# A change to a kernel

A Trainium2 kernel in Tile for eight cores. Each change is traced through the code before it is run; then its result is given, and at the end why.

## The inputs

From the reference program:

~~~python
D_MODEL = 1024
BATCH = 1
SEQ = 2048
DEPTH = 2
N_META = 16
BLOCK = 128
META_PAD = BLOCK - N_META
HEAD_DIM = 64
ROPE_THETA = 10000.0
NORM_EPS = 1e-6
NEG_INF = -1e30
SWA_HEADS = D_MODEL // (2 * HEAD_DIM)
SWA_KV_HEADS = SWA_HEADS // 4
SWA_GROUP = SWA_HEADS // SWA_KV_HEADS
SWA_WINDOW = 128
SWA_WIDTH = SWA_HEADS * HEAD_DIM
SWA_KV_WIDTH = SWA_KV_HEADS * HEAD_DIM
CONV_CHANNELS = D_MODEL // 2
CONV_WIDTH = 31
CONV_LN_EPS = 1e-5
SB_HEADS = D_MODEL // HEAD_DIM
SB_WIDTH = SB_HEADS * HEAD_DIM
AB_SPLITS = (SWA_WIDTH, SWA_KV_WIDTH, SWA_KV_WIDTH, SWA_WIDTH, 2 * CONV_CHANNELS, CONV_CHANNELS)
AB_IN = sum(AB_SPLITS)
AB_MIX = SWA_WIDTH + CONV_CHANNELS
SB_SPLITS = (SB_WIDTH, SB_WIDTH, SB_WIDTH, SB_WIDTH)
SB_IN = sum(SB_SPLITS)
N_EVEN = (DEPTH + 1) // 2
N_ODD = DEPTH // 2
kernel_name = "hybrid_swa_conformer_stickbreaking_trunk"
_drawn_inputs = setup_float32
def setup_float32(seed: int = 0) -> dict:
    key = jax.random.key(0)
    ks = jax.random.split(key, 16)
    f32 = jnp.float32
    nrm = lambda k, s: jax.random.normal(k, s, dtype=f32)
    return {
        "x": nrm(ks[0], (BATCH, SEQ, D_MODEL)),
        "meta_tokens": nrm(ks[1], (N_META, D_MODEL)),
        "ab_pre_norm": 1.0 + 0.05 * nrm(ks[2], (N_EVEN, D_MODEL)),
        "ab_w_in": nrm(ks[3], (N_EVEN, D_MODEL, AB_IN)) * D_MODEL ** -0.5,
        "ab_sinks": nrm(ks[4], (N_EVEN, SWA_HEADS)),
        "ab_conv_w": nrm(ks[5], (N_EVEN, CONV_WIDTH, CONV_CHANNELS)) * CONV_WIDTH ** -0.5,
        "ab_conv_b": 0.02 * nrm(ks[6], (N_EVEN, CONV_CHANNELS)),
        "ab_conv_ln_g": 1.0 + 0.05 * nrm(ks[7], (N_EVEN, CONV_CHANNELS)),
        "ab_conv_ln_b": 0.02 * nrm(ks[8], (N_EVEN, CONV_CHANNELS)),
        "ab_w_pw2": nrm(ks[9], (N_EVEN, CONV_CHANNELS, CONV_CHANNELS)) * CONV_CHANNELS ** -0.5,
        "ab_w_out": nrm(ks[10], (N_EVEN, AB_MIX, D_MODEL)) * AB_MIX ** -0.5,
        "ab_post_norm": 1.0 + 0.05 * nrm(ks[11], (N_EVEN, D_MODEL)),
        "sb_pre_norm": 1.0 + 0.05 * nrm(ks[12], (N_ODD, D_MODEL)),
        "sb_w_in": nrm(ks[13], (N_ODD, D_MODEL, SB_IN)) * D_MODEL ** -0.5,
        "sb_w_out": nrm(ks[14], (N_ODD, SB_WIDTH, D_MODEL)) * SB_WIDTH ** -0.5,
        "sb_post_norm": 1.0 + 0.05 * nrm(ks[15], (N_ODD, D_MODEL)),
    }
def setup_float32(seed=0):
    import zlib
    import numpy as np
    out = dict(_drawn_inputs(seed))
    spreads = {}
    factors = {'ab_sinks': 8.0, 'ab_conv_ln_b': 3.337}
    for name, (base, spread) in spreads.items():
        noise = np.random.default_rng([zlib.crc32(name.encode()), seed]).standard_normal(out[name].shape)
        drawn = base * np.exp(spread * noise) if base else spread * noise
        out[name] = __import__('jax').numpy.asarray(drawn.astype(out[name].dtype))
    for name, factor in factors.items():
        out[name] = (out[name] * factor).astype(out[name].dtype)
    return out
def setup_inputs():
    return {k: jnp.asarray(v).astype(jnp.bfloat16) for k, v in setup_float32(0).items()}
~~~

## The kernel

This version passes the check below. Parts that the changes do not touch are left out, as marked.

~~~python
import numpy as np
import ml_dtypes
import concourse.bass as bass
import concourse.tile as tile
from concourse import mybir
from concourse.kernels.custom_comms.mesh import tile_mesh_allgather_device
from concourse.libnrt import PhysicalAddress
from concourse.replica_groups import get_dma_mask_from_physical, logical_to_physical_core_id
F32 = mybir.dt.float32
BF = mybir.dt.bfloat16
I32 = mybir.dt.int32
ACT = mybir.ActivationFunctionType
ALU = mybir.AluOpType
AX = mybir.AxisListType
GROUPS = [list(range(8))]
NEG = -1e30
def input_shard_spec():
    return {}
def _consts():
    bf = ml_dtypes.bfloat16
    half = 32
    inv = 10000.0 ** (-np.arange(half, dtype=np.float64) / half)
    rope = np.zeros((8, 128, 2, 400), np.float32)
    for r in range(8):
        pos = np.concatenate([16 + 256 * r - 128 + np.arange(384), np.arange(16)]).astype(np.float64)
        ang = inv[:, None] * pos[None, :]
        rope[r, :, 0] = np.tile(np.cos(ang), (4, 1))
        rope[r, :, 1] = np.tile(np.sin(ang), (4, 1))
    rot = np.zeros((128, 128), np.float32)
    for h in range(2):
        for i in range(32):
            rot[64 * h + i, 64 * h + 32 + i] = -1.0
            rot[64 * h + 32 + i, 64 * h + i] = 1.0
    qi = np.arange(128)[:, None]
    kj = np.arange(128)[None, :]
    m0 = np.zeros((8, 128, 2, 272), np.float32)
    m0[:, :, :, 16:144] = np.where(kj > qi, 0.0, NEG)[None, :, None]
    m0[:, :, :, 144:272] = np.where(kj <= qi, 0.0, NEG)[None, :, None]
    m0[0, :, 0, 16:144] = NEG
    mm = np.where(np.arange(16)[None, :] <= np.arange(16)[:, None], 0.0, NEG).astype(np.float32)
    pad = np.zeros((8, 128, 256), np.float32)
    for row in (0, 64):
        pad[0, row, 0:112] = -60000.0
        pad[0, row, 128:240] = -60000.0
    flag = np.zeros((8, 128, 2), np.float32)
    flag[1:, :, 0] = 1.0
# ... lines 47 to 57 stand in the diff
def _engines_from(arm, rank):
    phys = logical_to_physical_core_id(arm.logical - arm.logical % 8 + rank)
    return bin(get_dma_mask_from_physical(phys, arm.pa.phys)).count("1")
def kernel(tc, ins, outs):
    nc = tc.nc
    out = outs[0]
    C = _consts()
    cd = {k: nc.inline_tensor(v, name="k_" + k) for k, v in C.items()}
    pid = nc.partition_id()
    x = ins["x"]
# ... lines 68 to 73 stand in the diff
        wl1 = st.enter_context(tc.sbuf_pool(name="wl1", bufs=1))
        keep = st.enter_context(tc.sbuf_pool(name="keep", bufs=1))
        psA = st.enter_context(tc.psum_pool(name="psA", bufs=2))
        psB = st.enter_context(tc.psum_pool(name="psB", bufs=1))
        psT = st.enter_context(tc.psum_pool(name="psT", bufs=1))
        xin = keep.tile([128, 3, 1024], BF, name="xin")
        xm = keep.tile([16, 1024], BF, name="xm")
        hstart = (pid * 256 + 1920) % 2048
# ... lines 82 to 96 stand in the diff
        lw = contextlib.ExitStack()
        win = lw.enter_context(tc.sbuf_pool(name="win", bufs=1, side="right"))
        wq = win.tile([128, 8, 768], BF, name="wq")
# ... lines 100 to 138 stand in the diff
        nc.gpsimd.memset(mhalf[:], -0.5)
# ... lines 140 to 150 stand in the diff
        nc.vector.tensor_copy(vec[:, 0:8], vps[:, 0:8])
        GAB, CB, LG, LB, GSB = 0, 8, 12, 16, 20
        def rstd_of(dst, ss, n, p=128):
            t = keep.tile([128, 4], F32, name="rs_tmp", tag="rs_tmp", bufs=4)
            nc.vector.tensor_scalar(t[:p, :n], ss, 1.0 / 1024, 1e-6, ALU.mult, ALU.add)
            nc.gpsimd.tensor_tensor(dst, t[:p, :n], mhalf[:p, :n], ALU.pow)
        a0 = l0.enter_context(tc.sbuf_pool(name="a0", bufs=1))
        hnT = a0.tile([128, 8, 400], BF, name="hnT")
        sq = a0.tile([128, 1024], BF, name="sq")
        ss0 = a0.tile([128, 4], F32, name="ss0")
        rs0 = a0.tile([128, 4], F32, name="rs0")
        nc.vector.memset(ss0[:], 1.0)
        xt = [(xin[:, 1, :], 128, 128), (xin[:, 2, :], 128, 256), (xin[:, 0, :], 128, 0), (xm[:], 16, 384)]
        for i, (t, p, c0) in enumerate(xt):
            nc.scalar.activation(sq[:p, :], t, ACT.Square, accum_out=ss0[:p, i:i + 1])
            rstd_of(rs0[:p, i:i + 1], ss0[:p, i:i + 1], 1, p)
            xn = a0.tile([128, 1024], BF, name="xn", tag="xn", bufs=2)
            nc.vector.tensor_scalar(xn[:p, :], t, rs0[:p, i:i + 1], None, ALU.mult)
            tp = psA.tile([128, 8, 128], BF, name="tp", tag="a")
# ... lines 170 to 175 stand in the diff
        def proj(ps, w, col, t0, t1, rhs=hnT):
            for c in range(8):
                nc.tensor.matmul(ps, w(c, col), rhs[:, c, t0:t1], start=(c == 0), stop=(c == 7))
        def w_lin(t):
            return lambda c, col: t[:, c, col:col + 128]
        qT = a0.tile([128, 4, 272], BF, name="qT")
        kT = a0.tile([128, 2, 400], BF, name="kT")
        wkd = a0.tile([128, 8, 2, 2, 64], BF, name="wkd")
        nc.gpsimd.tensor_copy(wkd[:, :, :, 0, :], wq[:, :, 512:640].rearrange("p c (k d) -> p c k d", k=2))
        nc.vector.tensor_copy(wkd[:, :, :, 1, :], wq[:, :, 512:640].rearrange("p c (k d) -> p c k d", k=2))
        def rope_out(dst, ps, t0, t1, n):
# ... lines 187 to 193 stand in the diff
            nc.vector.tensor_tensor(t2_[:, :n], ps2[:, :n], rope[:, 1, t0:t1], ALU.mult)
            nc.vector.tensor_tensor(dst, t1_[:, :n], t2_[:, :n], ALU.add)
        v0 = a0.tile([128, 4, 128], BF, name="v0")
        ps = psA.tile([128, 512], F32, name="psv", tag="a")
        for t in range(4):
            p = 128 if t < 3 else 16
            for c in range(8):
                nc.tensor.matmul(ps[:p, 128 * t:128 * t + 128], hnT[:, c, 128 * t:128 * t + p], wq[:, c, 640:768], start=(c == 0), stop=(c == 7))
        nc.scalar.copy(v0[:, 0:3, :], ps[:, 0:384].rearrange("p (t d) -> p t d", t=3))
        nc.scalar.copy(v0[:16, 3, :], ps[:16, 384:512])
        for k in range(2):
            ps = psA.tile([128, 512], F32, name="psk", tag="a")
            proj(ps[:, :400], lambda c, kk: wkd[:, c, kk].rearrange("p a d -> p (a d)"), k, 0, 400)
            rope_out(kT[:, k, :], ps[:, :400], 0, 400, 400)
        ub = a0.tile([128, 4, 336], BF, name="ub")
        nc.vector.memset(ub[:, :, 286:316], 0.0)
        nc.vector.memset(ub[:, :, 332:336], 0.0)
        xs4 = a0.tile([128, 16, 330], BF, name="xs4")
        def f_q(i):
            ps = psA.tile([128, 512], F32, name="psq", tag="a")
            proj(ps[:, :272], w_lin(wq), 128 * i, 128, 400)
            rope_out(qT[:, i, :], ps[:, :272], 128, 400, 272)
        def f_glu(i):
            psb = psA.tile([128, 512], F32, name="psgb", tag="a")
            proj(psb[:, :302], w_lin(wglu), 512 + 128 * i, 98, 400)
            tb = a0.tile([128, 302], BF, name="tb", tag="tb", bufs=2)
            nc.scalar.activation(tb[:], psb[:, :302], ACT.Tanh, scale=0.5)
            psa = psA.tile([128, 512], F32, name="psga", tag="a")
            proj(psa[:, :302], w_lin(wglu), 128 * i, 98, 400)
            nc.vector.scalar_tensor_tensor(ub[:, i, 0:286], tb[:, 0:286], 1.0, psa[:, 0:286], ALU.add, ALU.mult)
            nc.vector.scalar_tensor_tensor(ub[:, i, 316:332], tb[:, 286:302], 1.0, psa[:, 286:302], ALU.add, ALU.mult)
            if i % 2 == 1:
# ... lines 226 to 235 stand in the diff
            ps = psA.tile([128, 512], F32, name="psg", tag="a")
            proj(ps[:, :272], w_lin(w), 128 * i, 128, 400)
            tg = a0.tile([128, 272], BF, name="tg", tag="tg", bufs=2)
            nc.scalar.activation(tg[:], ps[:, :272], ACT.Tanh, scale=0.5)
            nc.vector.scalar_tensor_tensor(g[:, i, :], tg[:], 1.0, ps[:, :272], ALU.add, ALU.mult)
        mixT = a0.tile([128, 8, 272], BF, name="mixT")
        nsink = cpool.tile([128, 8], F32, name="nsink")
        state = {}
        def at_a(i, qb):
            kv = i // 2
            np_ = 128 if qb < 2 else 16
            nk = 272 if qb < 2 else 16
            q0 = 128 * qb
            sc = psB.tile([128, 2, 512], F32, name="sc", tag="b2", bufs=2)
            for h in range(2):
                r = slice(64 * h, 64 * h + 64)
                nc.tensor.matmul(sc[:np_, h, 0:16], qT[r, i, q0:q0 + np_], kT[r, kv, 384:400], start=True, stop=(qb < 2), skip_group_check=True)
                if qb < 2:
# ... lines 254 to 262 stand in the diff
            ns = nsink[:np_, 2 * i:2 * i + 2]
            nc.vector.scalar_tensor_tensor(m_[:np_], nm[:np_], 0.125, ns, ALU.mult, ALU.min)
            p_ = a0.tile([128, 2, 272], BF, name="p_", tag="p_", bufs=3)
            rsum = a0.tile([128, 4], F32, name="rsum", tag="rsum", bufs=3)
            dsk = a0.tile([128, 2], F32, name="dsk", tag="dsk", bufs=3)
            nc.vector.tensor_tensor(dsk[:np_], m_[:np_], ns, ALU.subtract)
            for h in range(2):
                nc.scalar.activation(p_[:np_, h, 0:nk], sc[:np_, h, 0:nk], ACT.Exp, bias=m_[:np_, h:h + 1], scale=0.125, accum_out=rsum[:np_, h:h + 1])
            nc.scalar.activation(rsum[:np_, 2:4], dsk[:np_], ACT.Exp)
            nc.vector.tensor_tensor(dsk[:np_], rsum[:np_, 0:2], rsum[:np_, 2:4], ALU.add)
            rd = a0.tile([128, 2], F32, name="rd", tag="rd", bufs=3)
            nc.vector.reciprocal(rd[:np_], dsk[:np_])
            for h in range(2):
                nc.vector.tensor_scalar(p_[:np_, h, 0:nk], p_[:np_, h, 0:nk], rd[:np_, h:h + 1], None, ALU.mult)
            state[i, qb] = p_
        def at_b(i, qb):
            p_ = state[i, qb]
            np_ = 128 if qb < 2 else 16
            tp = psT.tile([128, 2, 3, 128], BF, name="tpp", tag="t")
            pT = a0.tile([128, 2, 3, 128], BF, name="pT", tag="pT", bufs=3)
# ... lines 283 to 290 stand in the diff
            state[i, qb] = pT
        def at_c(i, qb):
            pT = state.pop((i, qb))
            vr = slice(64 * (i // 2), 64 * (i // 2) + 64)
            np_ = 128 if qb < 2 else 16
            q0 = 128 * qb
            o = psB.tile([128, 512], F32, name="o0", tag="b")
            for h in range(2):
                r = slice(64 * h, 64 * h + 64)
                nc.tensor.matmul(o[r, 0:np_], v0[0:16, 3, vr], pT[:16, h, 0, :np_], start=True, stop=(qb == 2))
                if qb < 2:
                    nc.tensor.matmul(o[r, 0:128], v0[:, qb, vr], pT[:, h, 1, :], start=False, stop=False)
                    nc.tensor.matmul(o[r, 0:128], v0[:, qb + 1, vr], pT[:, h, 2, :], start=False, stop=True)
            nc.vector.scalar_tensor_tensor(mixT[:, i, q0:q0 + np_], o[:, 0:np_], 0.5, ga[:, i, q0:q0 + np_], ALU.mult, ALU.mult)
        yb = a0.tile([128, 4, 272], BF, name="yb")
        cws = a0.tile([128, 8, 16], F32, name="cws")
# ... lines 307 to 319 stand in the diff
            for q in range(8):
                for g in range(4):
                    nc.tensor.matmul(ps[32 * g:32 * g + 32, :302], cwd[:, 4 * i + g, q, :], xs4[:, 4 * i + g, 4 * q:4 * q + 302], start=(q == 0), stop=(q == 7), skip_group_check=True, tile_position=(0, 32 * g))
            nc.scalar.activation(yb[:, i, 0:256], ps[:, 0:256], ACT.Identity, bias=vec[:, CB + i:CB + i + 1])
            nc.scalar.activation(yb[:, i, 256:272], ps[:, 286:302], ACT.Identity, bias=vec[:, CB + i:CB + i + 1])
        units = [(i, qb) for i in range(4) for qb in (0, 1, 2)]
        F = lambda f, *a: (lambda: f(*a))
        fillers = [F(f_q, 1), F(f_glu, 0), F(f_glu, 1), F(f_gate, wga, ga, 0), F(f_q, 2), F(f_glu, 2), F(f_glu, 3), F(f_gate, wga, ga, 1), F(f_q, 3),
                   F(f_gate, wga, ga, 2), F(f_gate, wga, ga, 3), F(f_gate, wgb, gb, 0), F(f_conv, 0), F(f_gate, wgb, gb, 1), F(f_conv, 1),
# ... lines 329 to 334 stand in the diff
                f = next(fl, None)
                if f:
                    f()
        for n in range(len(units) + 2):
            if n < len(units):
                at_a(*units[n])
# ... lines 341 to 355 stand in the diff
        nc.sync.dma_start(out=w1[2][:], in_=w1d[:, :, 2048:3072])
        a0b = l0.enter_context(tc.sbuf_pool(name="a0b", bufs=1, side="right", reuse_waits="tile"))
        ys = {}
        def wout0(t, cs):
            p = 128 if t < 2 else 16
            if t not in ys:
                ys[t] = psB.tile([128, 2, 512], F32, name="y", tag="b2", bufs=2)
            for n in range(2):
                for c in cs:
                    nc.tensor.matmul(ys[t][:p, n, :], mixT[:, c, 128 * t:128 * t + p], wo0[:, c, 512 * n:512 * n + 512], start=(c == 0), stop=(c == 7), skip_group_check=True)
        mps = psA.tile([128, 512], F32, name="mps", tag="a")
        for i in range(4):
            nc.tensor.matmul(mps[:, :272], onesb[:], yb[:, i, :], start=(i == 0), stop=(i == 3))
# ... lines 369 to 372 left out
        nc.vector.tensor_tensor(xc[:], yb[:], mean[:].unsqueeze(1).to_broadcast([128, 4, 272]), ALU.subtract)
# ... lines 374 to 376 left out
        for t in range(3):
            p = 128 if t < 2 else 16
            for i in range(4):
                nc.tensor.matmul(vps2[:p, t:t + 1], sqc[:, i, 128 * t:128 * t + p], onesb[:, 0:1], start=(i == 0), stop=(i == 3))
# ... lines 381 to 383 left out
        nc.vector.tensor_scalar(var[:, 0:2], vps2[:, 0:2], 1.0 / 512, 1e-5, ALU.mult, ALU.add)
        nc.vector.tensor_scalar(var[:16, 2:3], vps2[:16, 2:3], 1.0 / 512, 1e-5, ALU.mult, ALU.add)
        rv = a0b.tile([128, 4], F32, name="rv")
        nc.gpsimd.tensor_tensor(rv[:, 0:3], var[:, 0:3], mhalf[:, 0:3], ALU.pow)
        rb = psA.tile([128, 512], F32, name="rb", tag="a")
        for t in range(3):
            p = 128 if t < 2 else 16
            dg = a0b.tile([128, 128], F32, name="dg", tag="dg", bufs=2)
            nc.vector.tensor_scalar(dg[:p, :p], identf[:p, :p], rv[:p, t:t + 1], None, ALU.mult)
            nc.tensor.matmul(rb[:, 128 * t:128 * t + p], onesf[:p, :], dg[:p, :p], start=True, stop=True)
        c2 = a0b.tile([128, 4, 272], BF, name="c2")
        nc.vector.tensor_tensor(xc[:], xc[:], rb[:, 0:272].unsqueeze(1).to_broadcast([128, 4, 272]), ALU.mult)
        for i in range(4):
            nc.vector.tensor_scalar(xc[:, i, :], xc[:, i, :], vec[:, LG + i:LG + i + 1], vec[:, LB + i:LB + i + 1], ALU.mult, ALU.add)
        for i in range(2):
            nc.scalar.activation(sqc[:, 2 * i:2 * i + 2], xc[:, 2 * i:2 * i + 2], ACT.Tanh, scale=0.5)
            nc.vector.scalar_tensor_tensor(c2[:, 2 * i:2 * i + 2], sqc[:, 2 * i:2 * i + 2], 1.0, xc[:, 2 * i:2 * i + 2], ALU.add, ALU.mult)
        for j in range(4):
            ps = psA.tile([128, 512], F32, name="psp", tag="a")
            for i in range(4):
                nc.tensor.matmul(ps[:, :272], wpw[:, i, 128 * j:128 * j + 128], c2[:, i, :], start=(i == 0), stop=(i == 3))
# ... lines 405 to 412 stand in the diff
            p = 128 if t < 2 else 16
            y = ys[t][:p].rearrange("p a b -> p (a b)")
            sqt = a0b.tile([128, 1024], BF, name="sqt", tag="sqt", bufs=2)
            nc.scalar.activation(sqt[:p], y, ACT.Square, accum_out=st1[:p, 4 * t:4 * t + 1])
            rstd_of(st1[:p, 4 * t + 1:4 * t + 2], st1[:p, 4 * t:4 * t + 1], 1, p)
        def n_b(t):
            p = 128 if t < 2 else 16
            y = ys[t][:p].rearrange("p a b -> p (a b)")
            yg = a0b.tile([128, 1024], F32, name="yg", tag="yg", bufs=2)
            nc.vector.scalar_tensor_tensor(yg[:p], y, st1[:p, 4 * t + 1:4 * t + 2], gpost[:p, 0, :], ALU.mult, ALU.mult)
            xs = xin[:, 1 + t, :] if t < 2 else xm[:]
            if t < 2:
                hd = h1[:, t, :]
            else:
                hm = a0b.tile([16, 1024], F32, name="hm")
                hd = hm[:]
            nc.vector.tensor_tensor(hd, yg[:p], xs, ALU.add)
            hds[t] = hd
            sqt = a0b.tile([128, 1024], BF, name="sqt", tag="sqt", bufs=2)
            nc.scalar.activation(sqt[:p], hd, ACT.Square, accum_out=st1[:p, 4 * t + 2:4 * t + 3])
            rstd_of(st1[:p, 4 * t + 3:4 * t + 4], st1[:p, 4 * t + 2:4 * t + 3], 1, p)
        def n_c(t):
            p = 128 if t < 2 else 16
            hn = a0b.tile([128, 1024], BF, name="hn", tag="hn", bufs=2)
            nc.scalar.activation(hn[:p], hds[t], ACT.Copy, scale=st1[:p, 4 * t + 3:4 * t + 4])
            tp = psT.tile([128, 8, 128], BF, name="tp1", tag="t")
            for c in range(8):
                nc.tensor.transpose(tp[:, c, :p], hn[:p, 128 * c:128 * c + 128], ident[:p, :p])
            nc.vector.tensor_tensor(h1nT[:, :, 128 * t:128 * t + p], tp[:, :, :p], vec[:, GSB:GSB + 8].unsqueeze(2).to_broadcast([128, 8, p]), ALU.mult)
# ... lines 442 to 452 stand in the diff
        n_c(2)
        nc.vector.tensor_scalar(mt[:, :, 112:128], h1nT[:, :, 256:272], flag[:, 1:2], None, ALU.mult)
        l0.close()
        wl3 = st.enter_context(tc.sbuf_pool(name="wl3", bufs=1))
        wg1 = wl3.tile([128, 8, 1024], BF, name="wg1")
        nc.sync.dma_start(out=wg1[:], in_=w1d[:, :, 3072:4096])
# ... lines 459 to 474 stand in the diff
        def kown(i, t):
            ps = psA.tile([128, 512], F32, name="psk1", tag="a")
            proj(ps[:, :128], w_lin(w1[1]), 128 * i, 128 * t, 128 * t + 128, h1nT)
            nc.scalar.copy(kT1[:, 1 + t, i, :], ps[:, :128])
        def qown(i):
            ps = psA.tile([128, 512], F32, name="psq1", tag="a")
            proj(ps[:, :256], w_lin(w1[0]), 128 * i, 0, 256, h1nT)
            nc.scalar.copy(qT1[:, i, :], ps[:, :256])
        def vown(t):
            for n in range(2):
                ps = psA.tile([128, 512], F32, name="psv1", tag="a")
                for c in range(8):
                    nc.tensor.matmul(ps[:], h1nT[:, c, 128 * t:128 * t + 128], w1[2][:, c, 512 * n:512 * n + 512], start=(c == 0), stop=(c == 7))
                nc.scalar.copy(v1[:, 1 + t, 512 * n:512 * n + 512], ps[:])
        def gproj(i):
            ps = psA.tile([128, 512], F32, name="psg1", tag="a")
            proj(ps[:, :256], w_lin(wg1), 128 * i, 0, 256, h1nT)
            sg = a1.tile([128, 256], BF, name="sg", tag="sg", bufs=2)
            nc.scalar.activation(sg[:], ps[:, :256], ACT.Sigmoid)
            nc.vector.tensor_tensor(gT1[:, i, :], sg[:], ps[:, :256], ALU.mult)
        def kmeta():
            ps = psA.tile([128, 512], F32, name="pskm", tag="a")
            for i in range(8):
                proj(ps[:, 16 * i:16 * i + 16], w_lin(w1[1]), 128 * i, 112, 128, mt)
# ... lines 499 to 510 stand in the diff
        def sb_a(g, qb):
            z = psB.tile([128, 4, 256], F32, name="z", tag="b2", bufs=2)
            for hh in range(4):
# ... lines 514 to 528 stand in the diff
        def sb_b(g, qb):
            a_ = avs[g, qb]
# ... lines 531 to 538 stand in the diff
        def sb_c(g, qb):
            aT = avs.pop((g, qb))
            o = psB.tile([128, 2, 128], F32, name="o1", tag="b")
            for ii in range(2):
                i = 2 * g + ii
                for hh in range(2):
                    r = slice(64 * hh, 64 * hh + 64)
                    for b in range(2):
                        nc.tensor.matmul(o[r, ii, :], v1[:, qb + b, 128 * i + 64 * hh:128 * i + 64 * hh + 64], aT[:, 2 * hh + ii, b, :], start=(b == 0), stop=(b == 1), skip_group_check=True)
            nc.vector.tensor_tensor(mix1[:, 2 * g:2 * g + 2, 128 * qb:128 * qb + 128], o[:], gT1[:, 2 * g:2 * g + 2, 128 * qb:128 * qb + 128], ALU.mult)
        with tc.collective(replica_groups=GROUPS, shared_outs=[kT1[:, 0], v1[:, 0]], sems=2, alternate_barrier_sems=True) as cc:
            def send_halo(sem, dst, src):
                for arm in tc.SwitchCoreId([POOL], n=128):
                    r = arm.logical % 8
                    if r < 7:
                        pa, mask = _peer(arm, r + 1)
                        cc.remote_dma(dst, src, remote_sem=sem, pid=pa.pnc, routing_id=pa.rid, dma_engine_mask=mask)
                    else:
                        cc.wait_entry_barrier(synchronizes=[dst])
                    if r > 0:
                        cc.wait_inc(sem, _engines_from(arm, r - 1), acquire=[dst])
            for i in range(8):
                kown(i, 1)
            send_halo(cc.sems[0], kT1[:, 0].rearrange("p i t -> p (i t)"), kT1[:, 2].rearrange("p i t -> p (i t)"))
            for i in range(8):
                qown(i)
# ... lines 565 to 573 stand in the diff
            y = psB.tile([128, 2, 512], F32, name="y1", tag="b2", bufs=2)
            for n in range(2):
                for c in range(8):
                    nc.tensor.matmul(y[:, n, :], mix1[:, c, 128 * t:128 * t + 128], wo1[:, c, 512 * n:512 * n + 512], start=(c == 0), stop=(c == 7))
            sqt = a1.tile([128, 1024], BF, name="sqt1", tag="sqt1", bufs=1)
            ssf = a1.tile([128, 2], F32, name="ssf", tag="ssf", bufs=2)
            yf = y[:].rearrange("p a b -> p (a b)")
            nc.scalar.activation(sqt[:], yf, ACT.Square, accum_out=ssf[:, 0:1])
            rstd_of(ssf[:, 1:2], ssf[:, 0:1], 1)
            yg = a1.tile([128, 1024], F32, name="yg1", tag="yg1", bufs=1)
            nc.vector.scalar_tensor_tensor(yg[:], yf, ssf[:, 1:2], gpost[:, 1, :], ALU.mult, ALU.mult)
# ... lines 585 to 625 stand in the diff
~~~

## The check

Each version is built for the chip and then run in the instruction-level simulator with its race detector on. The run must end, and the outputs must be finite and agree with the reference within bounds. A version can fail by a data race, a semaphore race, a deadlock, NaN or inf, wrong values, a read of memory that it has not written, or a refusal by the build. The simulator fills memory that was never written with NaN and refuses most reads of bytes that still belong to an earlier tile. Tile gives a tile its slot at its first write; tiles of one tag take their slots in the order in which the code first writes them, while other ready work may be reordered; a deadlock over slots is found when the kernel is built.

## Change 1, to the kernel above

~~~diff
--- before.py
+++ after.py
@@ -47,11 +47,13 @@
     flag[0, :, 1] = 1.0
     cmask = np.zeros((128, 32), np.float32)
     cmask[np.arange(128), np.arange(128) % 32] = 0.5
-    return dict(cmask=cmask.astype(bf),
-        ident=np.eye(128).astype(bf), rotT=rot.T.copy().astype(bf), rope=rope.astype(bf),
-        m0=m0.astype(bf), mm=mm.astype(bf), pad=pad.astype(bf), flag=flag,
-        identf=np.eye(128, dtype=np.float32),
-    )
+    packa = np.zeros((128, 304), np.float32)
+    packa[:, 0:128] = np.eye(128)
+    packa[:, 128:256] = rot.T
+    packa[:, 256:288] = cmask
+    packa[0:16, 288:304] = mm
+    packb = np.concatenate([rope.reshape(8, 128, 800), m0.reshape(8, 128, 544), flag, pad[:, :, 0:128]], axis=2)
+    return dict(packa=packa.astype(bf), packb=packb.astype(bf))
 def _peer(arm, rank):
     phys = logical_to_physical_core_id(arm.logical - arm.logical % 8 + rank)
     return PhysicalAddress.from_phys(phys), get_dma_mask_from_physical(arm.pa.phys, phys)
@@ -68,6 +70,9 @@
     POOL, SP = mybir.EngineType.Pool, mybir.EngineType.SP
     gath_in = nc.dram_tensor("gath_in", [128, 2176], BF)
     gath = nc.dram_tensor("gath", [8, 128, 2176], BF)
+    cwdram = nc.dram_tensor("cwdram", [4, 8, 512], BF)
+    ubd = [nc.dram_tensor("ubd%d" % j, [256, 336], BF) for j in range(2)]
+    og = [nc.dram_tensor("og%d" % t, [8, 128, 1024], BF) for t in range(2)]
     import contextlib
     with contextlib.ExitStack() as st:
         cpool = st.enter_context(tc.sbuf_pool(name="const", bufs=1))
@@ -82,15 +87,14 @@
         nc.sync.dma_start(out=xin[:, 1, :], in_=x[0, bass.ds(pid * 256, 128), :])
         nc.sync.dma_start(out=xin[:, 2, :], in_=x[0, bass.ds(pid * 256 + 128, 128), :])
         nc.sync.dma_start(out=xin[:, 0, :], in_=x[0, bass.ds(hstart, 128), :])
-        ident = cpool.tile([128, 128], BF, name="ident")
-        nc.scalar.dma_start(out=ident[:], in_=cd["ident"][:, :])
+        packa = cpool.tile([128, 304], BF, name="packa")
+        nc.scalar.dma_start(out=packa[:], in_=cd["packa"][:, :])
+        ident, rotT, cmask, mm = packa[:, 0:128], packa[:, 128:256], packa[:, 256:288], packa[0:16, 288:304]
         vecs = cpool.tile([28, 128], BF, name="vecs")
         vl = [("ab_pre_norm", 8), ("ab_conv_b", 4), ("ab_conv_ln_g", 4), ("ab_conv_ln_b", 4), ("sb_pre_norm", 8)]
         vo = [0, 8, 12, 16, 20]
         nc.scalar.dma_start(out=vecs[0:8, :], in_=ins["ab_pre_norm"][0, :].rearrange("(c p) -> c p", p=128))
         nc.scalar.dma_start(out=xm[:], in_=ins["meta_tokens"][:, :])
-        for o, (k, n) in list(zip(vo, vl))[1:]:
-            nc.scalar.dma_start(out=vecs[o:o + n, :], in_=ins[k][0, :].rearrange("(c p) -> c p", p=128))
         w_in_d = ins["ab_w_in"][0].rearrange("(c p) n -> p c n", p=128)
         l0 = contextlib.ExitStack()
         w0 = l0.enter_context(tc.sbuf_pool(name="w0", bufs=1))
@@ -100,39 +104,31 @@
         wglu = win.tile([128, 8, 1024], BF, name="wglu")
         wga = win.tile([128, 8, 512], BF, name="wga")
         wgb = win.tile([128, 8, 512], BF, name="wgb")
-        nc.sync.dma_start(out=wq[:, :, 512:768], in_=w_in_d[:, :, 512:768])
-        nc.sync.dma_start(out=wq[:, :, 0:512], in_=w_in_d[:, :, 0:512])
-        rope = cpool.tile([128, 2, 400], BF, name="rope")
-        nc.sync.dma_start(out=rope[:], in_=cd["rope"][bass.ds(pid, 1)].rearrange("o p a t -> (o p) a t"))
-        rotT = cpool.tile([128, 128], BF, name="rotT")
-        nc.sync.dma_start(out=rotT[:], in_=cd["rotT"][:, :])
+        nc.sync.dma_start(out=wq[:], in_=w_in_d[:, :, 0:768])
+        packb = cpool.tile([128, 1474], BF, name="packb")
+        nc.sync.dma_start(out=packb[:], in_=cd["packb"][bass.ds(pid, 1)].rearrange("o p a -> (o p) a"))
+        rope = packb[:, 0:800].rearrange("p (a t) -> p a t", a=2)
+        m0 = packb[:, 800:1344].rearrange("p (a t) -> p a t", a=2)
+        pad = packb[:, 1346:1474]
         nc.sync.dma_start(out=wglu[:], in_=w_in_d[:, :, 1280:2304])
-        flag = cpool.tile([128, 2], F32, name="flag")
-        nc.sync.dma_start(out=flag[:], in_=cd["flag"][bass.ds(pid, 1)].rearrange("o p a -> (o p) a"))
-        m0 = cpool.tile([128, 2, 272], BF, name="m0")
-        nc.sync.dma_start(out=m0[:], in_=cd["m0"][bass.ds(pid, 1)].rearrange("o p a t -> (o p) a t"))
-        mm = cpool.tile([16, 16], BF, name="mm")
-        nc.sync.dma_start(out=mm[:], in_=cd["mm"][:, :])
+        for o, (k, n) in list(zip(vo, vl))[1:]:
+            nc.scalar.dma_start(out=vecs[o:o + n, :], in_=ins[k][0, :].rearrange("(c p) -> c p", p=128))
+        cwr = cpool.tile([128, 4, 32], BF, name="cwr")
+        nc.scalar.dma_start(out=cwdram[:, 0:7, :], in_=ins["ab_conv_w"][0, 0:28].rearrange("(q s) c -> s q c", s=4))
+        nc.scalar.dma_start(out=cwdram[:, 7, :], in_=ins["ab_conv_w"][0, 27:31])
+        nc.sync.dma_start(out=wga[:], in_=w_in_d[:, :, 768:1280])
+        nc.sync.dma_start(out=cwr[:], in_=cwdram[:, :, :].rearrange("s q (g c) -> (q g) s c", c=32))
         sink = cpool.tile([128, 8], BF, name="sink")
         nc.sync.dma_start(out=sink[:], in_=ins["ab_sinks"][0, :].partition_broadcast(128))
-        nc.sync.dma_start(out=wga[:], in_=w_in_d[:, :, 768:1280])
-        cwr = cpool.tile([128, 128], BF, name="cwr")
-        nc.vector.memset(cwr[:], 0.0)
-        for s in range(4):
-            nq = 8 if s < 3 else 7
-            for q in range(nq):
-                nc.sync.dma_start(out=cwr[16 * q:16 * q + 16, 32 * s:32 * s + 32], in_=ins["ab_conv_w"][0, 4 * q + s].rearrange("(g c) -> g c", c=32))
-        cmask = cpool.tile([128, 32], BF, name="cmask")
-        nc.sync.dma_start(out=cmask[:], in_=cd["cmask"][:, :])
         nc.sync.dma_start(out=wgb[:], in_=w_in_d[:, :, 2304:2816])
-        identf = cpool.tile([128, 128], F32, name="identf")
-        nc.sync.dma_start(out=identf[:], in_=cd["identf"][:, :])
         wpw = w0.tile([128, 4, 512], BF, name="wpw")
-        nc.sync.dma_start(out=wpw[:], in_=ins["ab_w_pw2"][0].rearrange("(c p) n -> p c n", p=128))
         wo0 = w0.tile([128, 8, 1024], BF, name="wo0")
-        nc.sync.dma_start(out=wo0[:], in_=ins["ab_w_out"][0].rearrange("(c p) n -> p c n", p=128))
         gpost = cpool.tile([128, 2, 1024], BF, name="gpost")
-        nc.sync.dma_start(out=gpost[:, 0, :], in_=ins["ab_post_norm"][0, :].partition_broadcast(128))
+        def late_loads():
+            nc.sync.dma_start(out=wpw[:], in_=ins["ab_w_pw2"][0].rearrange("(c p) n -> p c n", p=128))
+            nc.sync.dma_start(out=wo0[:], in_=ins["ab_w_out"][0].rearrange("(c p) n -> p c n", p=128))
+            for j, k in enumerate(("ab_post_norm", "sb_post_norm")):
+                nc.sync.dma_start(out=gpost[:, j, :], in_=ins[k][0, :].partition_broadcast(128))
         w1 = [wl1.tile([128, 8, 1024], BF, name="w1_%d" % j) for j in range(2)]
         w1d = ins["sb_w_in"][0].rearrange("(c p) n -> p c n", p=128)
         mhalf = cpool.tile([128, 4], F32, name="mhalf")
@@ -140,11 +136,11 @@
         onesb = cpool.tile([128, 128], BF, name="onesb")
         nc.vector.memset(onesb[:], 1.0)
         onesf = cpool.tile([128, 128], F32, name="onesf")
-        nc.gpsimd.memset(onesf[:], 1.0)
+        identf = cpool.tile([128, 128], F32, name="identf")
+        flag = cpool.tile([128, 2], F32, name="flag")
         kT1 = keep.tile([128, 3, 8, 128], BF, name="kT1")
         v1 = keep.tile([128, 3, 1024], BF, name="v1")
-        nc.gpsimd.memset(kT1[:, 0], 0.0)
-        nc.gpsimd.memset(v1[:, 0], 0.0)
+        mt = keep.tile([128, 8, 128], BF, name="mt")
         vec = cpool.tile([128, 28], F32, name="vec")
         vps = psT.tile([128, 152], BF, name="vps", tag="t")
         nc.tensor.transpose(vps[:, 0:8], vecs[0:8, :], ident[0:8, 0:8])
@@ -170,6 +166,12 @@
             for c in range(8):
                 nc.tensor.transpose(tp[:, c, :p], xn[:p, 128 * c:128 * c + 128], ident[:p, :p])
             nc.vector.tensor_tensor(hnT[:, :, c0:c0 + p], tp[:, :, :p], vec[:, GAB:GAB + 8].unsqueeze(2).to_broadcast([128, 8, p]), ALU.mult)
+        nc.gpsimd.memset(onesf[:], 1.0)
+        nc.gpsimd.memset(kT1[:, 0], 0.0)
+        nc.gpsimd.memset(v1[:, 0], 0.0)
+        nc.gpsimd.memset(mt[:], 0.0)
+        nc.gpsimd.tensor_copy(identf[:], ident)
+        nc.gpsimd.tensor_copy(flag[:], packb[:, 1344:1346])
         vps = psT.tile([128, 152], BF, name="vps", tag="t")
         nc.tensor.transpose(vps[:, 0:28], vecs[:], ident[0:28, 0:28])
         nc.vector.tensor_copy(vec[:, 8:28], vps[:, 8:28])
@@ -187,7 +189,7 @@
             qb = a0.tile([128, 400], BF, name="qb", tag="qb", bufs=2)
             nc.scalar.copy(qb[:, :n], ps)
             ps2 = psB.tile([128, 512], F32, name="ps2", tag="b")
-            nc.tensor.matmul(ps2[:, :n], rotT[:], qb[:, :n], start=True, stop=True)
+            nc.tensor.matmul(ps2[:, :n], rotT, qb[:, :n], start=True, stop=True)
             t1_ = a0.tile([128, 400], BF, name="r1", tag="r1", bufs=2)
             t2_ = a0.tile([128, 400], BF, name="r2", tag="r2", bufs=2)
             nc.vector.tensor_tensor(t1_[:, :n], qb[:, :n], rope[:, 0, t0:t1], ALU.mult)
@@ -226,10 +228,12 @@
                 j = i - 1
                 nc.vector.tensor_scalar(ub[:, j:j + 2, 0:30], ub[:, j:j + 2, 0:30], flag[:, 0:1], None, ALU.mult)
                 nc.vector.scalar_tensor_tensor(ub[:, j:j + 2, 14:30], ub[:, j:j + 2, 316:332], flag[:, 1:2], ub[:, j:j + 2, 14:30], ALU.mult, ALU.add)
-                xv = xs4[:].rearrange("p (i g) t -> p i g t", g=4)
+                ud = ubd[j // 2]
+                nc.sync.dma_start(out=ud[:, :].rearrange("(i p) t -> p i t", p=128), in_=ub[:, j:j + 2, :])
+                if j == 2:
+                    late_loads()
                 for s in range(4):
-                    for g in range(4):
-                        nc.sync.dma_start(out=xv[32 * s:32 * s + 32, j:j + 2, g, :], in_=ub[32 * g:32 * g + 32, j:j + 2, s:s + 330])
+                    nc.sync.dma_start(out=xs4[32 * s:32 * s + 32, 4 * j:4 * j + 8, :], in_=ud[:, s:s + 330].rearrange("(g c) t -> c g t", c=32))
         ga = a0.tile([128, 4, 272], BF, name="ga")
         gb = a0.tile([128, 4, 272], BF, name="gb")
         def f_gate(w, g, i):
@@ -254,9 +258,9 @@
                     nc.tensor.matmul(sc[:, h, 16:272], qT[r, i, q0:q0 + 128], kT[r, kv, q0:q0 + 256], start=True, stop=False, skip_group_check=True)
             for h in range(2):
                 if qb < 2:
-                    nc.tensor.matmul(sc[:, h, 16:272], ident[:], m0[:, qb, 16:272], start=False, stop=True, skip_group_check=True)
+                    nc.tensor.matmul(sc[:, h, 16:272], ident, m0[:, qb, 16:272], start=False, stop=True, skip_group_check=True)
                 else:
-                    nc.tensor.matmul(sc[:16, h, 0:16], ident[0:16, 0:16], mm[:], start=False, stop=True, skip_group_check=True)
+                    nc.tensor.matmul(sc[:16, h, 0:16], ident[0:16, 0:16], mm, start=False, stop=True, skip_group_check=True)
             nm = a0.tile([128, 2], F32, name="nm", tag="nm", bufs=3)
             nc.vector.tensor_reduce(nm[:np_], sc[:np_, :, 0:nk], AX.X, ALU.max, negate=True)
             m_ = a0.tile([128, 2], F32, name="m_", tag="m_", bufs=3)
@@ -283,8 +287,8 @@
             for h in range(2):
                 nc.tensor.transpose(tp[:16, h, 0, :np_], p_[:np_, h, 0:16], ident[:np_, :np_])
                 if qb < 2:
-                    nc.tensor.transpose(tp[:, h, 1, :], p_[:, h, 16:144], ident[:])
-                    nc.tensor.transpose(tp[:, h, 2, :], p_[:, h, 144:272], ident[:])
+                    nc.tensor.transpose(tp[:, h, 1, :], p_[:, h, 16:144], ident)
+                    nc.tensor.transpose(tp[:, h, 2, :], p_[:, h, 144:272], ident)
             nc.scalar.copy(pT[:16, :, 0, :np_], tp[:16, :, 0, :np_])
             if qb < 2:
                 nc.vector.tensor_copy(pT[:, :, 1:3, :], tp[:, :, 1:3, :])
@@ -307,13 +311,14 @@
         cwd = a0.tile([128, 16, 8, 32], BF, name="cwd")
         def f_cw():
             tpw = psT.tile([128, 128], BF, name="tpw", tag="t")
-            nc.tensor.transpose(tpw[:], cwr[:], ident[:])
+            nc.tensor.transpose(tpw[:], cwr[:].rearrange("p s c -> p (s c)"), ident)
             nc.scalar.copy(cws[:].rearrange("p q g -> p (q g)"), tpw[:])
+            nc.gpsimd.memset(cws[96:128, 7, :], 0.0)
             nc.vector.tensor_scalar(nsink[:], sink[:], -1.0, None, ALU.mult)
         def f_cwd(i):
-            nc.vector.tensor_tensor(
+            nc.gpsimd.tensor_tensor(
                 cwd[:, 4 * i:4 * i + 4],
-                cmask[:].unsqueeze(1).unsqueeze(1).to_broadcast([128, 4, 8, 32]),
+                cmask.unsqueeze(1).unsqueeze(1).to_broadcast([128, 4, 8, 32]),
                 cws[:].rearrange("p q g -> p g q")[:, 4 * i:4 * i + 4].unsqueeze(3).to_broadcast([128, 4, 8, 32]), ALU.mult)
         def f_conv(i):
             ps = psA.tile([128, 512], F32, name="psc", tag="a")
@@ -329,6 +334,8 @@
                    F(f_gate, wgb, gb, 2), F(f_conv, 2), F(f_gate, wgb, gb, 3), F(f_conv, 3)]
         f_q(0)
         f_cw()
+        for i in range(4):
+            f_cwd(i)
         fl = iter(fillers)
         def fill(n):
             for _ in range(n):
@@ -341,15 +348,12 @@
             fill(1)
             if 1 <= n <= len(units):
                 at_b(*units[n - 1])
-            if n in (2, 3, 4, 5):
-                f_cwd(n - 2)
             fill(1)
             if n >= 2:
                 at_c(*units[n - 2])
         fill(100)
         for j in (1, 0):
             nc.sync.dma_start(out=w1[j][:], in_=w1d[:, :, 1024 * j:1024 * (j + 1)])
-        nc.sync.dma_start(out=gpost[:, 1, :], in_=ins["sb_post_norm"][0, :].partition_broadcast(128))
         lw.close()
         wl2 = st.enter_context(tc.sbuf_pool(name="wl2", bufs=1, side="right", reuse_waits="tile"))
         w1.append(wl2.tile([128, 8, 1024], BF, name="w1_2"))
@@ -405,8 +409,6 @@
             nc.vector.scalar_tensor_tensor(mixT[:, 4 + j, :], ps[:, :272], 0.25, gb[:, j, :], ALU.mult, ALU.mult)
         h1 = keep.tile([128, 2, 1024], F32, name="h1")
         h1nT = keep.tile([128, 8, 272], BF, name="h1nT")
-        mt = keep.tile([128, 8, 128], BF, name="mt")
-        nc.gpsimd.memset(mt[:], 0.0)
         st1 = keep.tile([128, 16], F32, name="st1")
         hds = {}
         def n_a(t):
@@ -442,11 +444,13 @@
         wout0(1, range(4, 8))
         n_a(1)
         wout0(0, range(4, 8))
+        n_a(0)
         n_b(1)
-        n_a(0)
+        n_b(0)
         n_c(1)
-        n_b(0)
         n_c(0)
+        dummy = keep.tile([1, 1], F32, name="dummy")
+        nc.scalar.activation(dummy[:], mhalf[0:1, 0:1], ACT.Sigmoid)
         wout0(2, range(8))
         n_a(2)
         n_b(2)
@@ -459,16 +463,13 @@
         wo1 = wl3.tile([128, 8, 1024], BF, name="wo1")
         nc.sync.dma_start(out=wo1[:], in_=ins["sb_w_out"][0].rearrange("(c p) n -> p c n", p=128))
         a1 = st.enter_context(tc.sbuf_pool(name="a1", bufs=1))
-        pad = a1.tile([128, 128], BF, name="pad")
-        nc.sync.dma_start(out=pad[:], in_=cd["pad"][bass.ds(pid, 1)].rearrange("o p a -> (o p) a")[:, 0:128])
-        og = [a1.tile([128, 8, 1024], BF, name="og%d" % t) for t in range(2)]
         qT1 = a1.tile([128, 8, 256], BF, name="qT1")
         gT1 = a1.tile([128, 8, 256], BF, name="gT1")
         one_c = a1.tile([128, 4, 257], BF, name="one_c")
         nc.gpsimd.memset(one_c[:], 0.0)
         nc.gpsimd.memset(one_c[:, :, 256:257], 1.0)
         wts = []
-        for b in range(2):
+        for b in range(3):
             wt = a1.tile([128, 4, 257], F32, name="wt%d" % b)
             nc.gpsimd.memset(wt[:, :, 256:257], 0.0)
             wts.append(wt)
@@ -499,12 +500,16 @@
             kx = kT1[:, 0, :, 112:128]
             nc.vector.tensor_tensor(kx, kx, ps[:, 0:128].rearrange("p (i t) -> p i t", i=8), ALU.add)
         def vmeta():
-            for n in range(2):
-                ps = psA.tile([128, 512], F32, name="psvm", tag="a")
-                for c in range(8):
-                    nc.tensor.matmul(ps[:], mt[:, c, :], w1[2][:, c, 512 * n:512 * n + 512], start=(c == 0), stop=(c == 7))
-                vx = v1[:, 0, 512 * n:512 * n + 512]
-                nc.vector.tensor_tensor(vx, vx, ps[:], ALU.add)
+            ps = psA.tile([128, 512], F32, name="psvm", tag="a")
+            for i in range(8):
+                proj(ps[:, 16 * i:16 * i + 16], w_lin(w1[2]), 128 * i, 112, 128, mt)
+            vt = a1.tile([128, 8, 128], BF, name="vt")
+            nc.gpsimd.memset(vt[:], 0.0)
+            nc.scalar.copy(vt[:, :, 112:128], ps[:, 0:128].rearrange("p (i t) -> p i t", i=8))
+            tp = psT.tile([128, 8, 128], BF, name="tpv", tag="t")
+            for i in range(8):
+                nc.tensor.transpose(tp[:, i, :], vt[:, i, :], ident)
+            nc.vector.tensor_tensor(v1[:, 0], v1[:, 0], tp[:].rearrange("p i t -> p (i t)"), ALU.add)
         pl = a1.tile([128, 2, 16], F32, name="pl")
         avs = {}
         cnt = [0]
@@ -514,15 +519,15 @@
                 i, r = 2 * g + hh % 2, slice(64 * (hh // 2), 64 * (hh // 2) + 64)
                 nc.tensor.matmul(z[:, hh, :], qT1[r, i, 128 * qb:128 * qb + 128], kT1[r, qb:qb + 2, i, :], start=True, stop=(qb == 1), skip_group_check=True)
                 if qb == 0:
-                    nc.tensor.matmul(z[:, hh, 0:128], onesb[r, :], pad[r, 0:128], start=False, stop=True, skip_group_check=True)
-            w = wts[cnt[0] % 2]
+                    nc.tensor.matmul(z[:, hh, 0:128], onesb[r, :], pad[r, :], start=False, stop=True, skip_group_check=True)
+            w = wts[cnt[0] % 3]
             cnt[0] += 1
             nc.scalar.activation(w[:, :, 0:256], z[:], ACT.Sigmoid, scale=-0.125)
             nc.gpsimd.affine_select(out=w[:, :, 128:256], in_=w[:, :, 128:256], pattern=[[0, 4], [-1, 128]], compare_op=ALU.is_gt, fill=1.0, base=0, channel_multiplier=1)
             P = a1.tile([128, 4, 257], F32, name="P", tag="P", bufs=2)
             flat = lambda t: t[:].rearrange("p a t -> p (a t)")[:, ::-1]
             nc.vector.tensor_tensor_scan(flat(P), flat(w), flat(one_c), 1.0, ALU.mult, ALU.add)
-            a_ = a1.tile([128, 4, 256], BF, name="a_", tag="a_", bufs=2)
+            a_ = a1.tile([128, 4, 256], BF, name="a_", tag="a_", bufs=4)
             nc.vector.tensor_tensor(a_[:], P[:, :, 1:257], P[:, :, 0:256], ALU.subtract)
             nc.gpsimd.tensor_copy(pl[:, qb, 4 * g:4 * g + 4], P[:, :, 0])
             avs[g, qb] = a_
@@ -531,8 +536,8 @@
             tp = psT.tile([128, 4, 2, 128], BF, name="tpa", tag="t")
             for hh in range(4):
                 for b in range(2):
-                    nc.tensor.transpose(tp[:, hh, b, :], a_[:, hh, 128 * b:128 * b + 128], ident[:])
-            aT = a1.tile([128, 4, 2, 128], BF, name="aT", tag="aT", bufs=3)
+                    nc.tensor.transpose(tp[:, hh, b, :], a_[:, hh, 128 * b:128 * b + 128], ident)
+            aT = a1.tile([128, 4, 2, 128], BF, name="aT", tag="aT", bufs=6)
             nc.scalar.copy(aT[:], tp[:])
             avs[g, qb] = aT
         mix1 = a1.tile([128, 8, 256], BF, name="mix1")
@@ -565,9 +570,16 @@
                 kown(i, 0)
                 if i % 2:
                     sb_a(i // 2, 1)
+            kmeta()
+            sb_a(0, 0)
             vown(1)
             send_halo(cc.sems[1], v1[:, 0], v1[:, 2])
+        sb_b(0, 1)
+        sb_b(1, 1)
+        sb_a(1, 0)
         vown(0)
+        sb_b(2, 1)
+        sb_b(3, 1)
         nc.sync.dma_start(out=gath_in[:, :], in_=h1nT[:].rearrange("p c t -> p (c t)"))
         tile_mesh_allgather_device(tc, gath[:, :, :], gath_in[:, :], replica_groups=GROUPS)
         def wout1(t):
@@ -585,41 +597,37 @@
             ot = a1.tile([128, 1024], BF, name="ot", tag="ot", bufs=2)
             nc.vector.tensor_tensor(ot[:], yg[:], h1[:, t, :], ALU.add)
             return ot
-        with tc.collective(replica_groups=GROUPS, shared_outs=[og[0][:], og[1][:]], sems=2) as cc:
+        with tc.collective(replica_groups=GROUPS, shared_outs=[og[0][:, :, :], og[1][:, :, :]], sems=2) as cc:
             def collect(t, ot):
                 for arm in tc.SwitchCoreId([POOL, SP], n=128):
                     r = arm.logical % 8
                     if r:
                         pa, mask = _peer(arm, 0)
-                        cc.remote_dma(og[t][:, r, :], ot[:], remote_sem=cc.sems[t], pid=pa.pnc, routing_id=pa.rid, dma_engine_mask=mask)
+                        cc.remote_dma(og[t][r], ot[:], remote_sem=cc.sems[t], pid=pa.pnc, routing_id=pa.rid, dma_engine_mask=mask)
                     else:
-                        cc.wait_entry_barrier(synchronizes=[og[t][:]])
-                        cc.wait_inc(cc.sems[t], sum(_engines_from(arm, s) for s in range(1, 8)), acquire=[og[t][:]])
-                        dst = out[0].rearrange("(r t p) d -> t p r d", t=2, p=128)[t]
-                        nc.sync.dma_start(out=dst[:, 0, :], in_=ot[:])
-                        nc.sync.dma_start(out=dst[:, 1:8, :], in_=og[t][:, 1:8, :])
+                        cc.wait_entry_barrier(synchronizes=[og[t][:, :, :]])
+                        cc.wait_inc(cc.sems[t], sum(_engines_from(arm, s) for s in range(1, 8)), acquire=[og[t][:, :, :]])
+                        dst = out[0].rearrange("(r t p) d -> t r p d", t=2, p=128)[t]
+                        nc.sync.dma_start(out=dst[0], in_=ot[:])
+                        nc.sync.dma_start(out=dst[1:8], in_=og[t][1:8])
+            sb_a(2, 0)
             for i in range(4):
                 gproj(i)
-                if i % 2:
-                    sb_b(i // 2, 1)
-                    sb_c(i // 2, 1)
-            kmeta()
-            sb_a(0, 0)
+            vmeta()
+            for g in range(2):
+                sb_c(g, 1)
+            sb_b(0, 0)
+            sb_a(3, 0)
             for i in range(4, 8):
                 gproj(i)
-                if i % 2:
-                    sb_b(i // 2, 1)
-                    sb_c(i // 2, 1)
-            sb_a(1, 0)
+            for g in range(2, 4):
+                sb_c(g, 1)
+            sb_b(1, 0)
             ot1 = wout1(1)
             collect(1, ot1)
-            vmeta()
-            sb_a(2, 0)
-            sb_b(0, 0)
-            sb_c(0, 0)
-            sb_a(3, 0)
-            for g in range(1, 4):
-                sb_b(g, 0)
+            for g in range(4):
+                if g > 1:
+                    sb_b(g, 0)
                 sb_c(g, 0)
             ot0 = wout1(0)
             collect(0, ot0)
~~~

### Trace

1. Hunks in order.
- `_consts`: `packa` [128,304] and `packb` [8,128,1474] replace the separate constants.
- New DRAM: `cwdram` [4,8,512], `ubd` 2×[256,336], `og` 2×[8,128,1024].
- Loads: `packa` and `packb` with views into them, one `wq` load, `cwr` through `cwdram`, and `late_loads` for `wpw`, `wo0`, `gpost`.
- Memsets of `onesf`, `kT1[:,0]`, `v1[:,0]`, `mt` move later or earlier. `identf` and `flag` become Pool copies.
- `f_glu`: `ub` goes to `ubd`, then to `xs4`.
- `f_cw`: a memset of `cws[96:128, 7, :]` is added. `f_cwd` moves to Pool and before the attention loop.
- Norm order: `n_a(0)` comes earlier, and a dummy Sigmoid is added.
- Layer 1: three `wts`, `a_` bufs 4, `aT` bufs 6, `vmeta` through a transpose, `sb_a/b/c` and `kmeta` moved, `og` in DRAM.

2. Packed constants. For `packb`, 800 + 544 + 2 + 128 = 1474. The views are 0:800, 800:1344, flag 1344:1346 and pad 1346:1474, so the offsets agree. For `packa`, the views are 0:128, 128:256, 256:288 and rows 0:16 of 288:304, and these also agree. `flag` holds only 0 and 1, exact in bf16, and the Pool copy turns it back to F32 before `f_glu` uses it. `identf` is a Pool copy SBUF to SBUF from `ident`, which is legal. All 128 rows are loaded, so nothing unwritten is read.

3. Vectors. `vecs[0:8]` is loaded first and transposed alone. The other rows are loaded by lines that precede the full `vecs[:]` transpose in the code. Closed.

4. Conv weights. Which tap does each (s, q) hold? The old lines wrote `cwr[16 * q:16 * q + 16, 32 * s:32 * s + 32]` from `ab_conv_w[0, 4 * q + s]`, with q up to 7 for s<3 and zero for s=3, q=7. The new load `cwdram[:, 0:7, :]` from rows 0:28 as `"(q s) c -> s q c"` gives:
- q=0: s=0..3 hold rows 0..3.
- q=3: rows 12..15.
- q=6: rows 24..27.

These equal 4q+s.

5. The last trip is `cwdram[:, 7, :]` from `ab_conv_w[0, 27:31]`, four rows into s=0..3. So s=0 holds row 27, s=1 row 28, s=2 row 29 and s=3 row 30. The old code put 28, 29, 30 and zero there. Is the shift undone later?
- `cwr` is read as `"s q (g c) -> (q g) s c"`, so partition 16q+g holds [s, c]. The order of s is unchanged.
- The transpose gives `cws` partition 32s+c, column (q, g).
- `nc.gpsimd.memset(cws[96:128, 7, :], 0.0)` clears s=3, q=7, which is row 30. It moves nothing.

6. Does the data side shift to match? `xs4[32 * s:32 * s + 32, ...]` is loaded from `ud[:, s:s + 330]`, so block s is offset by s. `f_conv` is unchanged and reads `xs4[:, 4 * i + g, 4 * q:4 * q + 302]`. For q=7 the offsets are 28, 29, 30 for s=0,1,2. The weights there are rows 27, 28, 29. Row 27 is already used at q=6, s=3, offset 27. So taps 28 and 29 are misplaced weights, tap 30 receives w[29], and w[30] never contributes. Three of 31 taps are wrong for every channel and token. Each weight is an independent draw, so the error in the convolution has about sqrt(2·3/31) ≈ 0.44 of its rms. LayerNorm does not remove this. It passes through tanh, `wpw`, the `gb` gate and half of the `mixT` rows into the residual and then layer 1. All values stay finite.

7. `ubd` path. Row index is 128i+p. `"(g c) t -> c g t"` with c=32 gives g 0..7 = 4i+g', and the destination `4 * j:4 * j + 8` agrees for j=0 and j=2. `ub` columns 0:286, 286:316, 316:332 and 332:336 are all written, and s=3 reads up to column 333. Nothing unwritten is read.

8. DRAM ordering. A DMA that reads what an earlier DMA wrote needs a completion wait (the Trainium skill's "DMA: Bandwidth & Descriptors"). Here `cwdram` goes from the scalar queue to the sync queue, and `ubd` from sync to sync. No explicit waits are written. Tile generates semaphores from tracked accesses, and `gath_in` is a plain `nc.dram_tensor` written and then read in the same style. The tracker's code is not printed, so this remains a small residual risk.

9. Pool `f_cwd` reads partitions 96:128 of `cws` after a Pool memset of the same partitions, and after a ScalarE copy. All operands are in SBUF and the dependence is on a tile. `cwd` is complete before the first `f_conv`. No fault.

10. Slots. `a_` with 4 buffers: (0..3,1) fill them, and the fifth, `sb_a(0, 0)`, needs `sb_b(0, 1)`, which comes later in the code. Is that a cycle? `sb_b(0, 1)` transposes the first `a_` and copies to `aT`, and neither depends on the fifth `a_`. The old version already needed the same crossing, since its third `a_` with bufs=2 waited for an `sb_b` after the collective. Later, (1,0) needs (1,1), (2,0) needs (2,1) and (3,0) needs (3,1), whose `sb_b` calls all stand earlier. `aT` peaks at six: four for qb=1, then (0,0) and (1,0). No cycle follows.

11. `kmeta` inside the halo collective modifies `kT1[:, 0, :, 112:128]`. On ranks above 0 the K halo was acquired by `cc.wait_inc(sem, ..., acquire=[dst])` before it, and the neighbour writes only once. Rank 0 receives nothing and uses the memset zeros. `sb_a(0, 0)` comes after. Ordered.

12. `vmeta`: `vt` is [channel, i, token], zeroed and then written at 112:128. The `tpv` transposes give [token, channel] with 8×128×2 = 2048 bytes, one bank. The add has a single PSUM input. `v1[:, 0]` is acquired earlier and `sb_c(g, 0)` follows. Values are correct.

13. `og` in DRAM: slots 1..7 are written by peers and `og[t][1:8]` is read after the summed wait. Both sides are [7,128,1024]. Slot 0 is never read. Removing it from `a1` frees 32 KiB, against about 16 KiB added by `wt2`, `a_`, `aT` and `vt`, so space is no concern.

14. Norm order: `n_a(0)` before `n_b(1)` holds two `ys`. `ys[2]` is written only after both `n_b` calls in the code. The dummy Sigmoid reads the written `mhalf`. Fine.

15. Weighing. The shifted last tap group (steps 5 and 6) is certain on every schedule and every core, finite, and large in the conv branch. Unseen tracking of the DRAM scratch is only a possibility. The forecast is a run that ends with outputs that disagree with the reference.

Verdict before the run: it gives wrong values (chance of passing: 4 in 100).

### Result

The version was refused by the build.

~~~text
ValueError: Not enough space for pool "a0" with 68.15625 kb per partition, max_allocated=0 in MemoryType.SB. There was 67.875 kb per partition left
Pool allocated at kernel.py:184
~~~

## Trying a fix

Pool `a0` asks for 68.15625 kb and 67.875 kb are left: 288 bytes short. No `a0` tile grew; `cpool` and `keep`, standing earlier, did. With padding to 32 bytes, `ident`, `rotT`, `rope`, `m0`, `mm`, `cmask` and `flag` took 3328 bytes; `packa`, `packb` and `flag` take 608 + 2976 + 32 = 3616. The line for `packb`, with `pad` in it, likely sets this off; `dummy` adds 32. Step 13 counted only `a1`. A repair must free at least 288 bytes. `identf` holds 512 for exact ones and zeros already in `ident`, so `dg` can read `ident`; dropping it keeps both packs. Steps 5 and 6 also found `cwdram[:, 7, :]` loaded from row 27; it needs rows 28 to 30, and a finite fourth row.

~~~diff
--- before.py
+++ after.py
@@ -116,5 +116,6 @@
         cwr = cpool.tile([128, 4, 32], BF, name="cwr")
         nc.scalar.dma_start(out=cwdram[:, 0:7, :], in_=ins["ab_conv_w"][0, 0:28].rearrange("(q s) c -> s q c", s=4))
-        nc.scalar.dma_start(out=cwdram[:, 7, :], in_=ins["ab_conv_w"][0, 27:31])
+        nc.scalar.dma_start(out=cwdram[0:3, 7, :], in_=ins["ab_conv_w"][0, 28:31])
+        nc.scalar.dma_start(out=cwdram[3:4, 7, :], in_=ins["ab_conv_w"][0, 30:31])
         nc.sync.dma_start(out=wga[:], in_=w_in_d[:, :, 768:1280])
         nc.sync.dma_start(out=cwr[:], in_=cwdram[:, :, :].rearrange("s q (g c) -> (q g) s c", c=32))
@@ -137,5 +138,4 @@
         nc.vector.memset(onesb[:], 1.0)
         onesf = cpool.tile([128, 128], F32, name="onesf")
-        identf = cpool.tile([128, 128], F32, name="identf")
         flag = cpool.tile([128, 2], F32, name="flag")
         kT1 = keep.tile([128, 3, 8, 128], BF, name="kT1")
@@ -171,5 +171,4 @@
         nc.gpsimd.memset(v1[:, 0], 0.0)
         nc.gpsimd.memset(mt[:], 0.0)
-        nc.gpsimd.tensor_copy(identf[:], ident)
         nc.gpsimd.tensor_copy(flag[:], packb[:, 1344:1346])
         vps = psT.tile([128, 152], BF, name="vps", tag="t")
@@ -394,5 +393,5 @@
             p = 128 if t < 2 else 16
             dg = a0b.tile([128, 128], F32, name="dg", tag="dg", bufs=2)
-            nc.vector.tensor_scalar(dg[:p, :p], identf[:p, :p], rv[:p, t:t + 1], None, ALU.mult)
+            nc.vector.tensor_scalar(dg[:p, :p], ident[:p, :p], rv[:p, t:t + 1], None, ALU.mult)
             nc.tensor.matmul(rb[:, 128 * t:128 * t + p], onesf[:p, :], dg[:p, :p], start=True, stop=True)
         c2 = a0b.tile([128, 4, 272], BF, name="c2")
~~~

Freeing 512 bytes against 288 leaves 224 spare. `dg` stays F32 and its products are unchanged, since zeros and ones are exact in BF16. Rows 28 to 30 meet data offsets 28 to 30, and the memset clears the fourth block. A left-out use of `identf` would stop the build. What the build error hid weighs more: DRAM `og` as a shared output, the moved `sb_a` calls, and the Pool memset of `cws` before `f_cwd`. Chance of passing: 66 in 100.

The patched version passed the check.

The run confirms that the patched version builds and gives right values; it was not run on a chip. The patch cures both faults and takes back nothing but the `identf` tile and its Pool copy. It gives up no overlap that the code shows. One run tested both hunks together, so it does not prove the `cwdram` hunk by itself. Keeping `pad` in `a1` and dropping `dummy` would also free 288 bytes.

## Why change 1 failed

The deciding rule is that pools live at the same time must fit together in one partition. By the notes on tile allocation, an SBUF tile is charged on all 128 partitions and rounded up to 32 bytes. The preceding kernel fitted with 32 bytes spare, if pools are charged in full when placed. Its `pad` lived in `a1`, opened after `l0.close()` had released `a0`, and its `flag` existed once, while `packb` now holds a second copy.

On a chip. The build refuses this version, so no program exists and nothing reaches a chip.

The trace in hindsight. Step 13 went wrong: "so space is no concern". It weighed the relief in layer 1 and assumed that it covered everything. `a0` is placed earlier, beside `const`, `keep`, `wl1`, `w0` and `win`. Step 2 checked the column offsets of `packa` and `packb` but never their bytes. Two smaller slips changed nothing. Step 10 says that `aT` peaks at six, but `sb_c(0, 1)` and `sb_c(1, 1)` stand before `sb_b(0, 0)`, so in code order at most four are live. Step 7 says that s=3 reads up to column 333, but `ud[:, s:s + 330]` ends at column 332.

The printed shapes were enough. Those five pools sum to 143328 bytes; 208 KiB less that leaves 69664, already below the 69792 that `a0` needs. The message shows 160 bytes fewer still, which the printed tiles do not explain.

Steps 4 to 6 found a real second fault, but its wrong values were never run: the build stopped first, and the patched version mends it together with the space. It loads `28:31` into `cwdram[0:3, 7, :]`, loads row 30 again into the fourth row so that the load of `cwr` reads written data, and leaves the memset of `cws` to clear it.

To carry over. When constants are packed into wider tiles or moved into a long-lived pool, add up in padded bytes all pools that are live together, at each point where a pool is placed. Space freed in a pool opened later does not help one that is placed and released before it.
